# A change to a kernel

A Trainium2 kernel in Tile. Each change is traced through the code before it is run; then its result is given, and at the end why.

## The inputs

From the reference program:

~~~python
D_MODEL = 1024
BATCH = 1
SEQ = 512
DEPTH = 1
D_RNN = 1024
RNN_BLOCKS = 4
RNN_BW = D_RNN // RNN_BLOCKS
CONV_W = 4
LRU_C = 8.0
ATT_GROUPS = ((128, 1), (512, 4), (2048, 16))
N_GROUPS = len(ATT_GROUPS)
ATT_HEADS = 8
ATT_HEAD_DIM = 64
ATT_W = ATT_HEADS * ATT_HEAD_DIM
ATT_BLOCK = 128
OFF_XR = 0
OFF_YR = OFF_XR + D_RNN
OFF_Q = OFF_YR + D_RNN
OFF_K = OFF_Q + N_GROUPS * ATT_W
OFF_V = OFF_K + N_GROUPS * ATT_W
OFF_GA = OFF_V + N_GROUPS * ATT_W
OFF_GB = OFF_GA + D_MODEL
N_IN = OFF_GB + D_MODEL
N_EXPERTS = 32
TOP_K = 4
D_FF = D_MODEL
SWIGLU_ALPHA = 1.702
SWIGLU_LIMIT = 7.0
MOE_BLOCK = 128
PLE_DIM = 256
ALPHA = (2.0 * DEPTH) ** 0.25
BETA = (8.0 * DEPTH) ** -0.25
LN_EPS = 1e-5
kernel_name = 'hybrid_rglru_dilated_attn_moe_deepnorm'
_first_inputs = setup_inputs
_narrow_inputs = setup_inputs
~~~

The reference program's inputs, by name, type and shape:

~~~text
x: float32 [1, 512, 1024]
p: float32 [1, 1, 512, 256]
w_in: float32 [1, 1024, 8704]
conv_w: float32 [1, 4, 1024]
conv_b: float32 [1, 1024]
w_rg: float32 [1, 4, 256, 256]
b_rg: float32 [1, 1024]
w_ig: float32 [1, 4, 256, 256]
b_ig: float32 [1, 1024]
lru_lambda: float32 [1, 1024]
w_rnn_out: float32 [1, 1024, 1024]
w_att_out: float32 [1, 512, 1024]
w_out: float32 [1, 1024, 1024]
ln1_g: float32 [1, 1024]
ln1_b: float32 [1, 1024]
w_router: float32 [1, 1024, 32]
b_router: float32 [1, 32]
w_gate: float32 [1, 32, 1024, 1024]
b_gate: float32 [1, 32, 1024]
w_up: float32 [1, 32, 1024, 1024]
b_up: float32 [1, 32, 1024]
w_down: float32 [1, 32, 1024, 1024]
b_down: float32 [1, 32, 1024]
ln2_g: float32 [1, 1024]
ln2_b: float32 [1, 1024]
w_ple: float32 [1, 256, 1024]
w_ple_gate: float32 [1, 1024, 1024]
b_ple_gate: float32 [1, 1024]
ln3_g: float32 [1, 1024]
ln3_b: float32 [1, 1024]
~~~

## The kernel

This version passes the check below. Parts that the changes do not touch are left out, as marked.

~~~python
import math
from collections import deque
from contextlib import ExitStack
import concourse.bass as bass
import concourse.tile as tile
from concourse import mybir
from concourse.masks import make_identity
F32 = mybir.dt.float32
F32R = mybir.dt.float32r
BF16 = mybir.dt.bfloat16
I32 = mybir.dt.int32
U32 = mybir.dt.uint32
AF = mybir.ActivationFunctionType
OP = mybir.AluOpType
AX = mybir.AxisListType
PSUM = bass.MemoryType.PSUM
S = 512
D = 1024
KT = D // 128
R = 4
HEADS = 8
NG = 3
AW = 512
OFF_XR, OFF_YR, OFF_Q, OFF_K, OFF_V, OFF_GA, OFF_GB = 0, 1024, 2048, 3584, 5120, 6656, 7680
E = 32
TOP = 4
PLE = 256
SM = 64
ALPHA = 2.0 ** 0.25
EPS = 1e-5
NEG = -1e30
class InOrder:
    def __init__(self, tc, engine):
        self.tc, self.engine, self.on = tc, engine, False
    def __getattr__(self, name):
        method = getattr(self.engine, name)
        def call(*args, **kw):
            ins = method(*args, **kw)
            return self.tc.keep_in_program_order(ins) if self.on else ins
        return call
class TwoBanks:
    def __init__(self, tiles):
        self.tiles = tiles
    def __getitem__(self, key):
        return self.tiles[key[1].start // 512]
def build(tc, a, out):
    nc = tc.nc
    V, A, T = [InOrder(tc, engine) for engine in (nc.vector, nc.scalar, nc.tensor)]
    G = nc.gpsimd
    w_in = a["w_in"][0]
    def hi_lo(hi, lo, src):
        A.activation(hi, src, AF.Copy)
        V.tensor_tensor(lo, src, hi.bitcast(F32), op=OP.subtract)
    def mm3(ps, lhs, rhs, first, last):
        T.matmul(ps, lhs[0], rhs[0], start=first, stop=False)
        T.matmul(ps, lhs[0], rhs[1], start=False, stop=False)
        T.matmul(ps, lhs[1], rhs[0], start=False, stop=last)
    stacks = []
    def stack():
        stacks.append(ExitStack())
        return stacks[-1]
    top = stack()
    const = top.enter_context(tc.tile_pool(name="const", bufs=1))
    ident = const.tile([128, 128], F32, name="ident")
    make_identity(nc, ident)
    dram = top.enter_context(tc.tile_pool(name="dram", bufs=1, space=bass.MemoryType.DRAM))
    tab = dram.tile([S, D], F32, name="tab")
    gtab = dram.tile([S, E], F32, name="gtab")
    ytok = dram.tile([S * TOP, D], F32, name="ytok")
    stab = dram.tile([E // 2 * (128 + SM), 1], I32, name="stab")
    pled = dram.tile([S, D], F32, name="pled")
    phase1 = stack()
    wp = phase1.enter_context(tc.tile_pool(name="w", bufs=2))
    def w_load(parts, kt=KT):
        n = sum(p.shape[1] for p in parts)
        raw = wp.tile([128, kt, n], F32, name="wraw", bufs=2)
        c = 0
        for p in parts:
            m = p.shape[1]
            nc.sync.dma_start(raw[:, :, c:c + m], p.rearrange("(k p) n -> p k n", p=128))
            c += m
        return raw
    def w_split(raw, into=None):
        _, kt, n = raw.shape
        if into is None:
            into = [wp.tile([128, kt, n], F32R, name=name) for name in ("whi", "wlo")]
        hi, lo = into
        for k in range(0, kt, 4):
            c = slice(k, min(k + 4, kt))
            hi_lo(hi[:, c], lo[:, c], raw[:, c])
        return hi, lo
    def w_unit(parts, kt=KT, into=None):
        return w_split(w_load(parts, kt), into)
    def run_units(units):
        ws = [w_unit(*units[0][:2])]
        for n, (_, _, use) in enumerate(units):
            if n + 1 < len(units):
                ws.append(w_unit(*units[n + 1][:2]))
            use(ws[n])
    bgu = const.tile([128, D], F32R, name="bgu")
    bdn = const.tile([128, D], F32R, name="bdn")
    xt_st = stack()
    xtp = xt_st.enter_context(tc.tile_pool(name="xt", bufs=1))
    xth = xtp.tile([128, KT, S], F32R, name="xth")
    xtl = xtp.tile([128, KT, S], F32R, name="xtl")
    x_v = a["x"][0].rearrange("(r i) d -> i r d", r=R)
    out_v = out[0].rearrange("(r i) d -> i r d", r=R)
    def project(ps, w, m, ks=range(KT)):
        c = slice(m * 128, m * 128 + 128)
        for k in ks:
            mm3(ps, (w[0][:, k, c], w[1][:, k, c]), (xth[:, k], xtl[:, k]), k == 0, k == KT - 1)
    o_st = stack()
    op_ = o_st.enter_context(tc.tile_pool(name="o", bufs=1))
    def o_tile(p, dt=F32):
        return op_.tile([128, S], dt, name=f"o{p}", tag=f"o{p}")
    def gh_tile(n, dt=F32):
        return op_.tile([128, 2, S], dt, name=f"gh{n}", tag=f"gh{n}")
    ot = [o_tile(p) for p in range(4)]
    att = stack()
    ap_ = att.enter_context(tc.tile_pool(name="att", bufs=2))
    mk = att.enter_context(tc.tile_pool(name="mask", bufs=1))
    dr = att.enter_context(tc.tile_pool(name="attd", bufs=2, space=bass.MemoryType.DRAM))
    ps_p = att.enter_context(tc.tile_pool(name="psp", bufs=2, space=PSUM))
    ps_s = att.enter_context(tc.tile_pool(name="pss", bufs=2, space=PSUM))
    ps_t = att.enter_context(tc.tile_pool(name="pst", bufs=2, space=PSUM))
    ps_o = att.enter_context(tc.tile_pool(name="pso", bufs=1, space=PSUM))
    mask0 = mk.tile([128, 256], F32, name="mask0")
    mask12 = mk.tile([128, 2, 128], F32, name="mask12")
    with tc.tile_pool(name="mtmp", bufs=1) as mt:
        di = mt.tile([128, 256], I32, name="di")
        G.iota(di, pattern=[[-1, 256]], base=128, channel_multiplier=1)
        df = mt.tile([128, 256], F32, name="df")
        V.tensor_copy(df, di)
        d4 = mt.tile([128, 128], I32, name="d4")
        V.tensor_scalar(d4, di[:, 128:], 3, None, op0=OP.bitwise_and)
        d4f = mt.tile([128, 128], F32, name="d4f")
        V.tensor_copy(d4f, d4)
        t0 = mt.tile([128, 256], F32, name="t0")
# ... lines 139 to 144 left out
    def blk(n):
        return slice(n * 128, n * 128 + 128)
    def cls(r):
        return slice(r, S, R)
    def qkv_items(p, st):
        def cols(off, g, n=128):
            return w_in[:, off + g * AW + p * 128: off + g * AW + p * 128 + n]
        def to_q(g, ps):
            A.activation(st["q"][:, g], ps, AF.Copy)
        def to_k(g, ps):
            A.activation(st["k"][0:64, g, 0], ps[0:64], AF.Copy)
            V.tensor_copy(st["k"][64:128, g, 1], ps[64:128])
        def qk_item(n, ps=None):
            if n == 0:
                st["q"] = ap_.tile([128, NG, S], F32, name="q")
                st["k"] = ap_.tile([128, NG, 2, S], F32, name="k")
# ... lines 161 to 164 left out
            if ps is None:
                if n % 2 == 0:
                    st["w"] = w_unit([cols(off, g) for off, g, _ in todo[n:n + 2]])
                ps = ps_p.tile([128, S], F32, name="pp")
                project(ps, st["w"], n % (st["w"][0].shape[2] // 128))
            todo[n][2](todo[n][1], ps)
        def v0_item(n):
            if n == 0:
                st["w"] = w_unit([cols(OFF_V, 0, 256)])
                st["v0"] = ap_.tile([128, R, 256], F32, name="v0")
            ps = ps_p.tile([128, 2, 256], F32, name="pp")
            for j in range(2):
                c = blk(n + j)
                for k in range(KT):
                    mm3(ps[:, j], (xth[:, k, c], xtl[:, k, c]), (st["w"][0][:, k], st["w"][1][:, k]),
                        k == 0, k == KT - 1)
            A.activation(st["v0"][:, n:n + 2], ps, AF.Copy)
        def v12_item(classes):
            if classes[0] == 0:
                st["w12"] = [w_unit([cols(OFF_V, g, 256)[half * 512:half * 512 + 512] for g in (1, 2)], 4)
                             for half in range(2)]
                st["v12"] = ap_.tile([128, R, 512], F32, name="v12")
            pss = [ps_p.tile([128, 512], F32, name="pp") for _ in classes]
# ... lines 188 to 200 left out
    def gate_items():
        w = []
        def item(c):
            if c % 2 == 0:
                w.append(w_unit([w_in[:, OFF_YR + c * 128:OFF_YR + c * 128 + 256]]))
            ps = ps_p.tile([128, S], F32, name="pp")
            project(ps, w[-1], c % 2)
            A.activation(gh[c // 2][:, c % 2], ps, AF.Gelu_apprx_tanh)
        return [lambda c=c: item(c) for c in range(KT)]
    def att_a(p, n, st):
        if n == 0:
            st["st"] = ap_.tile([128, 2, R, 4], F32, name="st")
            st["u"] = ap_.tile([128, 2, R, 2, 64], F32, name="u")
# ... lines 214 to 216 left out
        s0 = ps_s.tile([128, 2, 256], F32, name="s")
# ... lines 218 to 220 left out
        s12 = ps_s.tile([128, 2, 256], F32, name="s")
# ... lines 222 to 224 left out
        nm = ap_.tile([128, 2, 2], F32, name="nm")
        for side, (s, mask, c) in enumerate(((s0, mask0, lo), (s12, mask12.rearrange("p a b -> p (a b)"), 0))):
            m = ap_.tile([128, 2, 256], F32, name=f"sm{side}")
# ... lines 228 to 235 left out
        if n == R - 1:
            t = st["other"] = ap_.tile([128, 2, R, 4], F32, name="other")
            d = [dr.tile([S, 4], F32, name=f"d{side}") for side in range(2)]
# ... lines 239 to 244 left out
    def att_b(n, sm):
        pts = []
        for side in range(2):
            bs = range(2) if n or side else (1,)
            tp = ps_t.tile([128, 2, 2, 128], F32, name="pt")
# ... lines 250 to 252 left out
            pt = ap_.tile([128, 2, 2, 128], F32, name=f"pt{side}")
# ... lines 254 to 260 left out
    def att_c(p, n, st, pts):
        o = ps_o.tile([128, 2, 2, 64], F32, name="o")
        v0, v12 = [sts[p - p % 2][key] for key in ("v0", "v12")]
        for h in range(2):
            c = p % 2 * 128 + h * 64
            for b in range(2) if n else (1,):
                T.matmul(o[:, 0, h], pts[0][:, h, b], v0[:, n - 1 + b, c:c + 64], start=b == 0 or n == 0, stop=b == 1)
        for h in range(2):
            for g in range(2):
                c = g * 256 + p % 2 * 128 + h * 64
                T.matmul(o[:, 1, h], pts[1][:, h, g], v12[:, n, c:c + 64], start=g == 0, stop=g == 1)
        A.activation(st["u"][:, :, n], o, AF.Copy)
    def att_d(p, st):
        own, other = st["st"], st["other"]
        top_ = ap_.tile([128, 2, R, 2], F32, name="top")
        V.tensor_tensor(top_, own[..., 0:2], other[..., 0:2], op=OP.max)
        e = ap_.tile([128, 2, 2, R, 2], F32, name="e")
        z = ap_.tile([128, 2, R, 2], F32, name="z")
# ... lines 279 to 288 left out
        oT = ps_o.tile([128, S], F32, name="oT")
# ... lines 290 to 306 left out
    for q in range(4):
        for kk in range(2):
            k = 2 * q + kk
            tp = ps_t.tile([128, S], F32, name="pt")
# ... lines 311 to 313 left out
        if q == 0:
            w = w_split(raw[0])
            ps = ps_p.tile([128, S], F32, name="pp")
# ... lines 317 to 348 left out
    mgp = mg_st.enter_context(tc.tile_pool(name="mg", bufs=1, side="right"))
    def mg_tile(j, c, dt=F32):
        return mgp.tile([128, S], dt, name=f"mg{j}_{c}", tag=f"mg{j}_{c}")
# ... lines 352 to 354 left out
    fp = mid.enter_context(tc.tile_pool(name="mid", bufs=2))
    oth = fp.tile([128, 4, S], F32R, name="oth", bufs=1)
    ghh = fp.tile([128, KT, S], F32R, name="ghh", bufs=1)
    otl, ghl = [], []
    mid_ps = stack()
    ps_p = mid_ps.enter_context(tc.tile_pool(name="psp", bufs=4, space=PSUM))
    ps_g = mid_ps.enter_context(tc.tile_pool(name="psg", bufs=4, space=PSUM))
    rnn = stack()
    r1 = rnn.enter_context(tc.tile_pool(name="rnn1", bufs=1))
    rp = rnn.enter_context(tc.tile_pool(name="rnn", bufs=2))
    pr = r1.tile([64, 128], F32, name="pr")
# ... lines 366 to 368 left out
    tp = ps_g.tile([128, 64], F32, name="pg")
    T.transpose(tp, pr, ident[:64, :64])
    par = r1.tile([128, 8, 8], F32, name="par")
    V.tensor_copy(par.rearrange("p j c -> p (j c)"), tp)
    lam = par[:, 7]
    sp = {n: r1.tile([128, 8], F32, name="sp_" + n) for n in ("z", "d", "w", "w2", "s", "m", "c", "c4")}
# ... lines 375 to 390 left out
    def rnn_in(n, w):
        xc[n] = rp.tile([128, 2, S], F32, name="xc")
        xcs[n] = [rp.tile([128, 2, S], F32R, name=name, bufs=1) for name in ("xch", "xcl")]
        for m in range(2):
            c = 2 * n + m
            ps = ps_p.tile([128, S], F32, name="pp")
            project(ps, w, m)
            xr = rp.tile([128, S + 3], F32, name="xr")
# ... lines 399 to 405 left out
    def rnn_out(n, w):
        r, g, q = [rp.tile([128, 2, S], F32, name="t_" + k, bufs=1) for k in "rgq"]
        for j, (t, row) in enumerate(((g, 6), (r, 5))):
            for m in range(2):
                c = slice(j * 256 + m * 128, j * 256 + m * 128 + 128)
                ps = ps_g.tile([128, S], F32, name="pg")
# ... lines 412 to 434 left out
    def gate(j, u, w):
        for m in range(2):
            ps = ps_p.tile([128, S], F32, name="pp")
            project(ps, w, m)
            A.activation(gates[j][2 * u + m], ps, AF.Sigmoid)
    def cols(w, u):
        return [w[:, u * 256:u * 256 + 256]]
# ... lines 442 to 452 left out
    bt = bt_st.enter_context(tc.tile_pool(name="bt", bufs=1))
    braw = bt.tile([128, 2, D], F32, name="braw")
# ... lines 455 to 467 left out
    lor = bt.tile([128, D], F32R, name="lor")
# ... lines 469 to 473 left out
    zero = bt.tile([128, D], F32, name="zero")
# ... lines 475 to 477 left out
    none = bt.tile([128, stab.shape[0] // 128], I32, name="none")
    G.memset(none, S * TOP)
    G.dma_start(stab.rearrange("(p n) o -> p (n o)", p=128), none)
    def branch(w, u, src, g, after):
        kt = len(src[1])
        for m in range(2):
            c = slice(m * 128, m * 128 + 128)
            ps = ps_p.tile([128, S], F32, name="pp")
            for k in range(kt):
                mm3(ps, (w[0][:, k, c], w[1][:, k, c]), (src[0][:, k], src[1][k]), k == 0, k == kt - 1)
            V.tensor_tensor(g[2 * u + m], g[2 * u + m], ps, op=OP.mult)
            after(2 * u + m)
    def merge(c):
        g = fp.tile([128, S], F32, name="g")
        V.tensor_tensor(g, gates[0][c], gates[1][c], op=OP.add)
        mgh[c], mgl[c] = [mg_tile(j, c, F32R) for j in range(2)]
        hi_lo(mgh[c], mgl[c], g)
    units = []
    for u in range(4):
# ... lines 497 to 506 left out
    w3 = ring.enter_context(tc.tile_pool(name="w3", bufs=1))
    wr_p = ring.enter_context(tc.tile_pool(name="ring", bufs=2))
    mo = stack()
    mp = mo.enter_context(tc.tile_pool(name="moe1", bufs=1))
    slots = {"wraw": (wp, 2), "ring": (wr_p, 4), "ringb": (wr_p, 2)}
    order = deque(["ring"] * 4 + ["ring2"] * 2 + ["wraw"] * 2)
    w_n = [0]
    def w_pair(shape):
        w_n[0] += 1
        pool = w3 if w_n[0] % 3 == 0 else wp
        return [pool.tile(shape, F32R, name=name) for name in ("whi", "wlo")]
    def slot(tag, shape, dt=F32):
        pool, m = slots[tag]
        return pool.tile(shape, dt, name=tag, tag=tag, bufs=m)
    def next_slot(shape):
        order.rotate(-1)
        return slot(order[-1], shape)
    mats, regs = {}, {}
    srcs = {"g": a["w_gate"][0], "u": a["w_up"][0], "d": a["w_down"][0]}
    loads = deque([(0, "g"), (0, "u")])
    for e in range(E):
        loads += [(e + 1, "g"), (e, "d"), (e + 1, "u")] if e < E - 2 else []
    loads += [(E - 1, "g"), (E - 1, "u"), (E - 2, "d")]
    loads = deque((e, k, q) for e, k in loads for q in range(4))
    perm = mp.tile([1, E], I32, name="perm")
    def load_next(n=4):
        for _ in range(min(n, len(loads))):
            e, k, q = loads.popleft()
            t = next_slot([128, 2, D])
            if e and e not in regs:
                regs[e] = nc.values_load(perm[0:1, e:e + 1], engines=[mybir.EngineType.SP], min_val=0, max_val=E - 1,
                                         skip_runtime_bounds_check_because="a permutation of the experts")
            src = srcs[k][bass.ds(regs[e], 1)].rearrange("o (p k) f -> p (o k) f", k=KT) if e else \
                srcs[k][0].rearrange("(p k) f -> p k f", k=KT)
            nc.sync.dma_start(t, src[:, 2 * q:2 * q + 2])
            mats[e, k, q] = t
    x1_st = stack()
    x1p = x1_st.enter_context(tc.tile_pool(name="x1", bufs=1))
    rt = x1_st.enter_context(tc.tile_pool(name="rt", bufs=2))
    acc = mp.tile([128, R, D], F32, name="acc")
    x1 = acc
    epst = mp.tile([128, 1], F32, name="epst")
    V.memset(epst, EPS)
    ps_r = ps_g
    def bcast(ap, shape):
        return ap.to_broadcast(shape)
    def row(src):
        return src.rearrange("(o d) -> o d", o=1)
    def norm(pool, x, st, g, b):
        mv = pool.tile([128, 2], F32, name="mv", bufs=2)
        V.bn_aggr(mv, st)
        rs = pool.tile([128, 1], F32, name="rs", bufs=2)
        A.activation(rs, mv[:, 1:2], AF.Sqrt, bias=epst)
        V.scalar_tensor_tensor(x, x, mv[:, 0:1], g, op0=OP.subtract, op1=OP.mult)
        V.reciprocal(rs, rs)
        V.scalar_tensor_tensor(x, x, rs, b, op0=OP.mult, op1=OP.add)
    ln1 = x1p.tile([128, 2, D], F32, name="ln1")
# ... lines 564 to 567 left out
    st1 = x1p.tile([128, R, 4, 6], F32, name="st1")
    wro = x1p.tile([128, KT, E], F32, name="wro")
    nc.sync.dma_start(wro, a["w_router"][0].rearrange("(p k) e -> p k e", k=KT))
    bro = x1p.tile([E, 1], F32, name="bro")
    nc.sync.dma_start(bro, a["b_router"][0].rearrange("(e o) -> e o", o=1))
    ie = x1p.tile([128, E], F32, name="ie")
    G.iota(ie, pattern=[[1, E]], base=0, channel_multiplier=0, allow_small_or_imprecise_dtypes=True)
    ip = mp.tile([128, 1], F32, name="ip")
    G.iota(ip, pattern=[[0, 1]], base=0, channel_multiplier=1, allow_small_or_imprecise_dtypes=True)
    ip2 = mp.tile([128, 1], F32, name="ip2")
    V.tensor_scalar(ip2, ip, 63.5, -64.0, op0=OP.is_gt, op1=OP.mult)
    V.tensor_tensor(ip2, ip2, ip, op=OP.add)
    two = mp.tile([128, SM], F32, name="two")
    V.tensor_tensor(two, ident[:, 0:SM], ident[:, SM:128], op=OP.add)
    first = mp.tile([128, 1], F32R, name="first")
    V.memset(first.bitcast(F32), 0.0)
    V.memset(first.bitcast(F32)[0:1], 1.0)
    pick = mp.tile([128, E], F32R, name="pick")
    V.memset(pick.bitcast(F32), 0.0)
    pickb = {k: mp.tile([128, E], F32R, name="pick_" + k) for k in "gu"}
    for t in pickb.values():
        V.memset(t.bitcast(F32), 0.0)
    half = x1p.tile([E, E // 2, 2], F32, name="half")
    V.memset(half[:, :, 0], 1.0)
    V.memset(half[:, :, 1], 0.5)
    selb = mp.tile([128, 128], F32R, name="selb")
    V.memset(selb.bitcast(F32)[96:128], 0.0)
    V.memset(selb.bitcast(F32)[96:98], 1.0)
    mT = x1p.tile([E, S], F32, name="mT")
    one = x1p.tile([E, 1], F32, name="one")
    V.memset(one, 1.0)
    eidx = x1p.tile([E, 1], F32, name="eidx")
    V.tensor_scalar(eidx, ip[0:E], 0.25, None, op0=OP.add)
    own = x1p.tile([E, 1], F32, name="own")
    V.scalar_tensor_tensor(own, ident[0:E, 0:1], -1e5, ip[0:E], op0=OP.mult, op1=OP.add)
    gst = mp.tile([96, S], F32R, name="gst")
    cum = mp.tile([128, S], F32R, name="cum")
    V.memset(cum.bitcast(F32), 0.0)
    gd = mp.tile([128, R, E], F32, name="gd")
    ohs = mp.tile([128, R, TOP, E], F32, name="ohs")
    evs = mp.tile([128, R, TOP], F32, name="evs")
    picks = []
    def route(r):
        c = slice(r * 128, r * 128 + 128)
        xt1 = rt.tile([128, KT, 128], F32, name="xt1", bufs=1)
        xv = x1[:, r].rearrange("p (q k) -> p k q", k=KT)
        for j in range(2):
            tp = ps_r.tile([128, 4, 128], F32, name="pg")
            for k in range(4):
                T.transpose(tp[:, k], xv[:, 4 * j + k], ident)
            if j:
                V.tensor_copy(xt1[:, 4 * j:4 * j + 4], tp)
            else:
                A.activation(xt1[:, 4 * j:4 * j + 4], tp, AF.Copy)
        lp = ps_r.tile([E, 128], F32, name="pg")
        for k in range(KT):
            T.matmul(lp, wro[:, k], xt1[:, k], start=k == 0, stop=k == KT - 1)
        lT = rt.tile([E, 128], F32, name="lT")
        A.activation(lT, lp, AF.Identity, bias=bro)
        lq = ps_r.tile([128, E], F32, name="pg")
        T.transpose(lq, lT, ident[:E, :E])
        lg = rt.tile([128, E], F32, name="lg")
        V.tensor_copy(lg, lq)
        v8 = rt.tile([128, 8], F32, name="v8", bufs=R)
        i8 = rt.tile([128, 8], U32, name="i8")
        V.max(v8, lg)
        V.max_index(i8, v8, lg)
        idf = rt.tile([128, TOP], F32, name="idf")
        V.tensor_copy(idf, i8[:, :TOP])
        sh = [128, TOP, E]
        oh = ohs[:, r]
        V.tensor_tensor(oh, bcast(ie[:, None, :], sh), bcast(idf[:, :, None], sh), op=OP.is_equal)
        mm = rt.tile([128, E], F32, name="mm")
        V.tensor_reduce(mm, oh.rearrange("p k e -> p e k"), axis=AX.X, op=OP.add)
        tq = ps_r.tile([E, 128], F32, name="pg")
        T.transpose(tq, mm, ident)
        V.tensor_copy(mT[:, c], tq)
        picks.append(v8)
    def weigh(r):
        v8, oh, ev = picks[r], rt.tile([128, TOP, E], F32, name="oh"), evs[:, r]
        sh = [128, TOP, E]
        nv = rt.tile([128, 1], F32, name="nv")
        V.tensor_scalar(nv, v8[:, 0:1], -1.0, None, op0=OP.mult)
        es = rt.tile([128, 1], F32, name="es")
        A.activation(ev, v8[:, :TOP], AF.Exp, bias=nv, accum_out=es)
        V.reciprocal(es, es)
        V.tensor_scalar(ev, ev, es, None, op0=OP.mult)
        V.tensor_tensor(oh, ohs[:, r], bcast(ev[:, :, None], sh), op=OP.mult)
        V.tensor_reduce(gd[:, r], oh.rearrange("p k e -> p e k"), axis=AX.X, op=OP.add)
        A.dma_start(gtab[r * 128:r * 128 + 128], gd[:, r])
    def small(e):
        return e % 2 == 1
    def on_chip(e):
        return e >= E - 2
    sel, wts, poss = {}, {}, {}
    def index(e, cb):
        T.matmul(cb, bcast(pick[:, e:e + 1] if e else first, [128, 128]), cum, start=True, stop=True)
        pos = mp.tile([128, 1], F32, name="pos", bufs=2)
        V.tensor_scalar(cb, cb, ip2 if small(e) else ip, None, op0=OP.is_le, op1=OP.add, accum_out=pos)
        sel[e] = mp.tile([128, 1], I32, name="idx", bufs=4)
        V.tensor_copy(sel[e], pos)
    def fetch(into, src, idx, n=128):
        G.indirect_dma_start(out=into[:n], out_offset=None, in_=src,
                             in_offset=bass.IndirectOffsetOnAxis(ap=idx[:n], axis=0),
                             bounds_check=src.shape[0] - 1, oob_is_err=False)
    def gather(e):
        idx = sel[e] if e in sel else toks[:, e:e + 1]
        if small(e):
            fetch(xgs, tab, idx, SM)
        else:
            fetch(xg, tab, idx)
        if on_chip(e):
            wtg = mp.tile([128, E], F32, name="wtg", bufs=2)
            G.memset(wtg, 0.0)
            fetch(wtg, gtab, idx)
            wts[e] = wtg
    wo = []
    for u in range(4):
        into = w_pair([128, KT, 256]) if u < 3 else [slot("ring", [128, KT, 256], F32R) for _ in range(2)]
        wo.append(w_unit(cols(a["w_out"][0], u), into=into))
    pw = w_unit([a["w_ple"][0]], kt=2, into=[slot("ringb", [128, 2, D], F32R) for _ in range(2)])
    p4 = slot("wraw", [128, R, PLE])
    nc.sync.dma_start(p4, a["p"][0, 0].rearrange("(r i) c -> i r c", r=R))
    pT = [x1p.tile([128, 2, S], F32R, name=f"pT{j}") for j in range(2)]
    for k in range(2):
        tp = ps_r.tile([128, S], F32, name="pg")
        for r in range(R):
            T.transpose(tp[:, r * 128:r * 128 + 128], p4[:, r, k * 128:k * 128 + 128], ident)
        hi_lo(pT[0][:, k], pT[1][:, k], tp)
    load_next(2)
    for r in range(R):
        t = slice(r * 128, r * 128 + 128)
        for u in range(4):
            c = slice(u * 256, u * 256 + 256)
            ps = ps_p.tile([128, 256], F32, name="pp")
# ... lines 703 to 712 left out
    mr = mr_st.enter_context(tc.tile_pool(name="mr", bufs=2, side="right"))
    slots["ring2"] = (mr, 2)
    xg = mr.tile([128, D], F32, name="xg", bufs=1)
    G.memset(xg, 0.0)
    xgs = mr.tile([128, D], F32, name="xgs", bufs=1)
    G.memset(xgs, 0.0)
    load_next(6)
    for r in range(R - 1):
        weigh(r)
# ... lines 722 to 724 left out
    index(0, ps_r.tile([128, S], F32, name="pg"))
    gather(0)
    def col(name):
        return x1p.tile([E, 1], F32, name=name)
    n_e = cum.bitcast(F32)[0:E, S - 1:S]
    key, keyq, rank, pos_e, t16 = [col(n) for n in ("key", "keyq", "rank", "pos_e", "t16")]
    cap = mp.tile([E, 1], F32, name="cap")
    ones = x1p.tile([E, 128], F32, name="ones")
    V.memset(ones, 1.0)
    V.tensor_scalar(key, n_e, 32.0, own, op0=OP.mult, op1=OP.subtract)
    V.tensor_scalar(keyq, key, 0.25, None, op0=OP.add)
    def across(v, n):
        dg = x1p.tile([E, E], F32, name="dg", bufs=2)
        V.tensor_scalar(dg, ident[:E, :E], v, None, op0=OP.mult)
        ps = ps_r.tile([n, E], F32, name="pg")
        T.matmul(ps, ones[:, 0:n], dg, start=True, stop=True)
        return ps
    jk = x1p.tile([E, E], F32, name="jk")
    V.tensor_scalar(jk, across(key, E), keyq, None, op0=OP.is_gt, op1=OP.add, accum_out=rank)
    V.tensor_scalar(t16, rank, E / 2 - 0.5, None, op0=OP.is_gt)
    V.tensor_scalar(pos_e, t16, float(1 - E), None, op0=OP.mult)
# ... lines 746 to 749 left out
    tq = ps_r.tile([1, E], F32, name="pg")
    T.matmul(tq, eidx, pk, start=True, stop=True)
    V.tensor_copy(perm, tq)
    hv = half.rearrange("e a b -> e (a b)")
# ... lines 754 to 757 left out
    tq = ps_r.tile([1, E], F32, name="pg")
    T.transpose(tq, t16, ident[:E, :E])
    big = mp.tile([1, 1], F32, name="big")
    V.tensor_reduce(big, tq, axis=AX.X, op=OP.max)
    V.tensor_scalar(big, big, 0.0, None, op0=OP.max)
    bigi = mp.tile([1, 1], I32, name="bigi")
    V.tensor_copy(bigi, big)
    rows = mp.tile([128, 3, E], F32, name="rows")
# ... lines 766 to 770 left out
    for r in range(R):
        c = slice(r * 128, r * 128 + 128)
        for j in range(2):
            h = slice(512 * j, 512 * j + 512)
            ps = ps_p.tile([128, 512], F32, name="pp")
# ... lines 776 to 782 left out
    mw = wk_st.enter_context(tc.tile_pool(name="mw", bufs=2))
    ps_g = wk_st.enter_context(tc.tile_pool(name="psg", bufs=1, space=PSUM))
    ps_u = wk_st.enter_context(tc.tile_pool(name="psu", bufs=1, space=PSUM))
    ps_y = wk_st.enter_context(tc.tile_pool(name="psy", bufs=2, space=PSUM))
    ps_t = wk_st.enter_context(tc.tile_pool(name="pst", bufs=1, space=PSUM))
    HS = [slice(0, 512), slice(512, 1024)]
    def numbers(t):
        G.iota(t, pattern=[[1, S]], base=0, channel_multiplier=0, allow_small_or_imprecise_dtypes=True)
        return t
    def turned(src):
        v = src.rearrange("p (q k) -> p k q", k=KT)
        tp = ps_t.tile([128, KT, 128], F32, name="pt")
        for k in range(KT):
            T.transpose(tp[:, k], v[:, k], ident)
        return tp
    def homes(name, n, whole=False):
        pool = mw if n else mr
        return [pool.tile([128, KT, 128], F32 if whole else F32R, name=name + p, bufs=1) for p in ("h" if whole else "hl")]
    def into_homes(into, tp, j):
        c = slice(4 * j, 4 * j + 4)
        if len(into) == 1:
            A.activation(into[0][:, c], tp[:, c], AF.Copy)
        else:
            hi_lo(into[0][:, c], into[1][:, c], tp[:, c])
    def turn(name, src, n, whole=False):
        tp, into = turned(src), homes(name, n, whole)
        for j in range(2):
            into_homes(into, tp, j)
        return into
    def halves(name, src, pool):
        t = pool.tile([128, KT, 128], F32R, name=name, bufs=1)
        hi_lo(t[:, :, 0:SM], t[:, :, SM:], src)
        return [t]
    def fold(ps):
        s = mw.tile([128, KT, 128], F32, name="gs", bufs=1)
        for j, h in enumerate(HS):
            A.activation(s[:, :, j * 64:j * 64 + 64], ps[:, h].rearrange("p (q k) -> p k q", k=KT), AF.Copy)
        def to_psum():
            tp = ps_t.tile([128, KT, SM], F32, name="pt")
            for k in range(KT):
                T.matmul(tp[:, k], s[:, k], two, start=True, stop=True)
            return tp
        return to_psum
    pairs = {}
    to_split = deque(key for e, k in [(0, "g")] + [u for e in range(E - 1) for u in (
        ((e, "u"), (e + 1, "g"), (e, "d")) if e < E - 2 else ((e, "u"), (e + 1, "g"), (e + 1, "u")))]
        for key in [(e, k, q) for q in range(4)])
    pair_at = deque(["wp", "w3", "wp", "ringb"])
    def split_ahead():
        if to_split and to_split[0] == (E - 3, "d", 0) and "ringb" in pair_at:
            pair_at.remove("ringb")
        if not to_split or len(pairs) >= len(pair_at):
            return
        key = to_split.popleft()
        at = pair_at[0]
        pair_at.rotate(-1)
        shape = [128, 2, D]
        if at == "ringb":
            pair = [slot("ringb", shape, F32R) for _ in range(2)]
        else:
            pair = [{"wp": wp, "w3": w3}[at].tile(shape, F32R, name=name) for name in ("whi", "wlo")]
        hi_lo(*pair, mats.pop(key))
        pairs[key] = pair
        load_next(1)
    def products(ps, key, terms, first):
        q = key[2]
        for kk in range(2):
            k = 2 * q + kk
            for n, (x, w) in enumerate(terms):
                for h in HS:
                    T.matmul(ps[:, h], x[:, k], w[:, kk, h], start=first and k == 0 and n == 0,
                             stop=k == KT - 1 and n == len(terms) - 1)
    def terms3(lhs, hi, lo):
        return ((lhs[0], hi), (lhs[0], lo)) + tuple((x, hi) for x in lhs[1:])
    def bias_row(ps, e, kind):
        for h in HS:
            T.matmul(ps[:, h], bcast(pickb[kind][:, e:e + 1], [128, 128]), bgu[:, h], start=True, stop=False)
    def times(ps, lhs, e, k, pre={}, post={}):
        bias = k in "gu"
        if bias:
            bias_row(ps, e, k)
        for q in range(4):
            for task in pre.get(q, ()):
                task()
            split_ahead()
            products(ps, (e, k, q), terms3(lhs, *pairs.pop((e, k, q))), not bias)
            for task in post.get(q, ()):
                task()
    def times_whole(ps, lhs, key, between=None):
        for q in range(4):
            products(ps, (*key, q), ((lhs[0].bitcast(F32), mats.pop((*key, q))),), True)
            load_next(1)
            if between:
                between(q)
    def times_over(ps, lhs, k):
        for q in range(4):
            hi, lo = [slot("ringb", [128, 2, D], F32R) for _ in range(2)]
            for kk, part in enumerate(mats.pop((-1, k, q))):
                hi_lo(hi[:, kk], lo[:, kk], part)
            products(ps, (-1, k, q), terms3(lhs, hi, lo), True)
    C7 = 7.0 / (1.0 + math.exp(-1.702 * 7.0))
    xT, sg, hT, ys, psd, tps, ups = {}, {}, {}, {}, {}, {}, {}
    def x_turn(e):
        tps[e] = turned(xgs if small(e) else xg)
    def x_homes(e, j):
        if j == 0 and on_chip(e):
            wt = mw.tile([128, 1], F32, name="wt")
            junk = mw.tile([128, E], F32, name="oh", bufs=1)
            V.scalar_tensor_tensor(junk, rows[:, 0], float(e), wts[e], op0=OP.is_equal, op1=OP.mult, accum_out=wt)
            wts[e] = wt
            position(e)
        if small(e):
            if j == 0:
                xT[e] = halves("xh", tps.pop(e)[:, :, 0:SM], mw)
        else:
            if j == 0:
                xT[e] = homes("x", 0)
            into_homes(xT[e], tps[e], j)
    def gate_out(e):
        ps = psd.pop((e, "g"))
        if small(e):
            ups[e, "g"] = fold(ps)
            return
        sg[e] = mw.tile([128, D], F32, name="sg", bufs=1)
        for h in HS:
            A.activation(sg[e][:, h], ps[:, h], AF.Gelu_apprx_sigmoid)
    def gate_fold(e):
        tps[e] = ups.pop((e, "g"))()
    def gelu(e):
        sg[e] = mw.tile([128, KT, SM], F32, name="sg", bufs=1)
        A.activation(sg[e], tps.pop(e), AF.Gelu_apprx_sigmoid)
    def up_out(e, j):
        ps, s, h = psd[e, "u"], sg[e], HS[j]
        V.tensor_scalar(ps[:, h], ps[:, h], 8.0, -6.0, op0=OP.min, op1=OP.max)
        V.scalar_tensor_tensor(s[:, h], s[:, h], C7, ps[:, h], op0=OP.min, op1=OP.mult)
    def h_turn(e):
        psd.pop((e, "u"))
        tps[e] = turned(sg.pop(e))
    def h_homes(e, j):
        if j == 0:
            hT[e] = homes("h", 1, e == E - 2)
        into_homes(hT[e], tps[e], j)
    def up_fold(e):
        tps[e] = ups.pop((e, "u"))()
    def up_in(e):
        ups[e, "u"] = fold(psd.pop((e, "u")))
    def up_small(e):
        tp, t = tps.pop(e), sg[e]
        V.tensor_scalar(tp, tp, 8.0, -6.0, op0=OP.min, op1=OP.max)
        V.scalar_tensor_tensor(t, t, C7, tp, op0=OP.min, op1=OP.mult)
    def h_small(e):
        hT[e] = halves("hh", sg.pop(e), mw)
    def store(e, y, n):
        G.indirect_dma_start(out=ytok, out_offset=bass.IndirectOffsetOnAxis(ap=slotn[:n, e:e + 1], axis=0),
                             in_=y, in_offset=None, bounds_check=S * TOP - 1, oob_is_err=False)
    def result(e):
        ps = psd.pop((e, "d"))
        if small(e):
            y, low = [mw.tile([SM, D], F32, name=name, bufs=1) for name in ("yh", "gs")]
# ... lines 942 to 946 left out
        else:
            y = mw.tile([128, D], F32, name="yh", bufs=1)
# ... lines 949 to 951 left out
    def finish(ps, pos, wt, iS, names=("yh", "gs", "xh")):
        yh, yl, put = [mw.tile([128, n], F32R, name=name, bufs=1) for name, n in zip(names, (D, D, S))]
        V.tensor_scalar(put, iS, pos, None, op0=OP.is_equal)
        for h in HS:
            A.activation(yh[:, h], ps[:, h], AF.Copy, scale=wt)
            V.scalar_tensor_tensor(yl[:, h], ps[:, h], wt, yh[:, h].bitcast(F32), op0=OP.mult, op1=OP.subtract)
        return yh, yl, put
    def down_whole(e, between):
        if e == E - 1:
            ps = ps_g.tile([128, D], F32, name="pg")
            names = ("yh", "gs", "xh")
        else:
            ps = TwoBanks([ps_y.tile([128, 512], F32, name="py") for _ in range(2)])
            names = ("hh", "hl", "sg")
        times_whole(ps, hT.pop(e), (e, "d"), between)
        ys[e] = finish(ps, poss[e], wts[e], iS, names)
    def place(ps, e, r, h, first, last):
        yh, yl, put = ys[e]
        c = slice(r * 128, r * 128 + 128)
        T.matmul(ps, put[:, c], yh[:, h], start=first, stop=False)
        T.matmul(ps, put[:, c], yl[:, h], start=False, stop=last)
    got = {}
    def bring(r, k):
        n = r * TOP + k
        if n % 2 == 0:
            got[n // 2] = slot(("ringb", "ring")[n // 2 % 2], [128, 2, D])
            G.dma_start(got[n // 2], ytok.rearrange("(r i k) d -> r i k d", r=R, k=TOP)[r][:, k:k + 2])
    def add(r, k):
        n = r * TOP + k
        V.scalar_tensor_tensor(acc[:, r], got[n // 2][:, n % 2], evs[:, r, k:k + 1], acc[:, r], op0=OP.mult, op1=OP.add)
    srow = mp.tile([128, R * TOP], I32, name="srow")
    rown = mp.tile([128, R * TOP], I32, name="rown")
    G.iota(rown.rearrange("p (r k) -> p r k", r=R), pattern=[[128 * TOP, R], [1, TOP]], base=0, channel_multiplier=TOP)
    slotn = mp.tile([128, E], I32, name="slotn")
    toks = mp.tile([128, E], I32, name="toks")
    def token_rows():
        cT, far, where = [mw.tile([128, R, E], F32, name=name, bufs=1) for name in ("xh", "hl", "hh")]
        yrow = mw.tile([128, R * TOP], F32, name="gpos", bufs=1)
        tq = ps_y.tile([128, R, E], F32, name="py")
# ... lines 991 to 1003 left out
    def fill(n):
        ins = G.indirect_dma_start(out=stab, out_offset=bass.IndirectOffsetOnAxis(ap=srow[:, n:n + 1], axis=0),
                             in_=rown[:, n:n + 1], in_offset=None, bounds_check=stab.shape[0] - 1, oob_is_err=False)
        tc.declare_no_dep(ins.ins, group="fills", reason="no two choices share a slot")
        tc.add_to_no_dep_group("fills", ins.ins)
    def slot_rows():
        v = stab.rearrange("(j c) o -> c (j o)", c=128 + SM)
        pairs_ = slotn.rearrange("p (j t) -> p j t", t=2)
        G.dma_start(pairs_[:, :, 0], v[0:128])
        for rows_ in (slice(0, SM), slice(SM, 128)):
            G.dma_start(pairs_[rows_, :, 1], v[128:])
    def slot_tokens():
        V.tensor_scalar(toks, slotn, 2, None, op0=OP.logical_shift_right)
    def position(e):
        poss[e] = mp.tile([128, 1], F32, name="pos", bufs=2)
        V.tensor_copy(poss[e], toks[:, e:e + 1])
    def turned_gates():
        tq = ps_y.tile([E, S], F32, name="py")
        for r in range(R):
            T.transpose(tq[:, r * 128:r * 128 + 128], gd[:, r], ident)
        A.activation(gst[0:E], tq, AF.Copy)
        A.activation(gst[E:2 * E], tq, AF.Copy)
        V.tensor_tensor(gst[2 * E:3 * E], tq, gst[0:E].bitcast(F32), op=OP.subtract)
    most = nc.values_load(bigi[0:1, 0:1], min_val=0, max_val=S,
                          skip_runtime_bounds_check_because="a count of tokens")
    with tc.If(most > 0):
        cumd = dram.tile([E, S], F32, name="cumd")
        eyed = dram.tile([E, E], F32, name="eyed")
        capd = dram.tile([E, 1], F32, name="capd")
# ... lines 1033 to 1035 left out
        sl, sl0 = [mw.tile([128, 1], F32, name=name, bufs=1) for name in ("sl", "sl0")]
        V.tensor_copy(sl0, ip)
        with tc.For_i(0, (S - SM) // 128 + 1, 1):
            with tc.For_i(0, E, 1) as e:
                de = bass.ds(e, 1)
                cb = mw.tile([128, S], F32, name="hl", bufs=1)
# ... lines 1042 to 1044 left out
                pos = mw.tile([128, 1], F32, name="gpos", bufs=1)
                V.tensor_scalar(cb, cb, sl, None, op0=OP.is_le, op1=OP.add, accum_out=pos)
                idx = mw.tile([128, 1], I32, name="gidx", bufs=1)
                V.tensor_copy(idx, pos)
                fetch(xg, tab, idx)
                wtg = mw.tile([128, E], F32, name="gwtg", bufs=1)
                V.memset(wtg, 0.0)
                fetch(wtg, gtab, idx)
                oh = mw.tile([128, E], F32, name="oh", bufs=1)
                nc.sync.dma_start(oh, eyed[de].to_broadcast([128, E]))
                wt = mw.tile([128, 1], F32, name="gwt", bufs=1)
# ... lines 1056 to 1058 left out
                h = mw.tile([128, D], F32, name="sg", bufs=1)
                for k, bias in (("g", "b_gate"), ("u", "b_up"), ("d", None)):
                    src = srcs[k][de].rearrange("o (p k) f -> p (o k) f", k=KT)
                    for q in range(4):
                        mats[-1, k, q] = [mw.tile([128, D], F32, name=name, bufs=1) for name in ("xh", "gs")]
                        for kk, t in enumerate(mats[-1, k, q]):
                            G.dma_start(t, src[:, 2 * q + kk])
                    ps = {"g": ps_g, "u": ps_u, "d": ps_g}[k].tile([128, D], F32, name={"g": "pg", "u": "pu", "d": "pg"}[k])
                    times_over(ps, lhs, k)
                    if bias:
                        br = mw.tile([128, D], F32, name="yh", bufs=1)
# ... lines 1070 to 1078 left out
                ys[-1] = finish(ps, pos, wt, numbers(mw.tile([128, S], F32, name="hl", bufs=1)))
                for r in range(R):
                    for c in HS:
                        ps = ps_y.tile([128, 512], F32, name="py")
# ... lines 1083 to 1089 left out
    for _ in range(2):
        split_ahead()
# ... lines 1092 to 1094 left out
    index(1, ps_y.tile([128, S], F32, name="py"))
    gather(1)
    split_ahead()
    def direct(e):
        index(e, ps_y.tile([128, S], F32, name="py"))
    def plan(*tasks):
        by = {}
        for q, task, *args in tasks:
            by.setdefault(q, []).append(lambda task=task, args=args: task(*args))
        return by
    def gate_mm(e, pre, post):
        psd[e, "g"] = ps_g.tile([128, D], F32, name="pg")
        times(psd[e, "g"], xT[e], e, "g", pre, post)
    def up_mm(e, pre, post):
        psd[e, "u"] = ps_u.tile([128, D], F32, name="pu")
        times(psd[e, "u"], xT.pop(e), e, "u", pre, post)
    def down_mm(e, pre, post):
        psd[e, "d"] = TwoBanks([ps_y.tile([128, 512], F32, name="py") for _ in range(2)])
        times(psd[e, "d"], hT[e], e, "d", pre, post)
        del hT[e]
    def scale(q):
        V.tensor_scalar(acc[:, q], acc[:, q], ALPHA, None, op0=OP.mult)
    def first_rows():
        for _ in range(2):
            order.remove("ring")
    gate_mm(0, {}, plan((0, direct, 2), (0, gather, 2), (1, token_rows), *[(1, fill, n) for n in range(R * TOP)],
                        (2, direct, 3), (3, turned_gates)))
    gate_out(0)
    for e in range(E - 1):
# ... lines 1124 to 1131 left out
        pre.append((2, x_homes, f, 0))
        if not small(f):
            pre.append((3, x_homes, f, 1))
        post = [t for t in post if len(t) < 3 or t[2] < E]
        if last:
            post += [(q, bring, n // TOP, n % TOP) for q in range(4) for n in (2 * q, 2 * q + 1)]
            pre.append((0, first_rows))
        up_mm(e, plan(*pre), plan(*post))
# ... lines 1140 to 1153 left out
        if small(f):
            post.append((1, gate_fold, f))
            pre.append((3, gelu, f))
        if not last:
            down_mm(e, plan(*pre), plan(*post))
        else:
# ... lines 1160 to 1162 left out
    WG = [128, KT, 256]
    wg = []
    wgv = a["w_ple_gate"][0].rearrange("(p k) n -> p k n", k=KT)
    loads += [(E - 1, "d", q) for q in range(4)]
    load_next(2)
    for u in range(4):
        t = w3.tile(WG, F32, name=("whi", "wlo")[u]) if u < 2 else slot("ring2", WG)
        nc.sync.dma_start(t, wgv[:, :, u * 256:u * 256 + 256])
        wg.append(t)
        if u == 1:
            load_next(2)
    def ln_rows(names, tag):
        t = slot(tag, [128, 2, D])
        for j, name in enumerate(names):
            nc.sync.dma_start(t[:, j], bcast(row(a[name][0]), [128, D]))
        return t[:, 0], t[:, 1]
    def rows_of(src, tag):
        got = []
        for r in range(R):
            if r % 2 == 0:
                t = slot(tag, [128, 2, D])
            nc.sync.dma_start(t[:, r % 2], src[r * 128:r * 128 + 128])
            got.append(t[:, r % 2])
        return got
    lns = []
    def wg_split(u):
        if u < 2:
            pair = [wp.tile(WG, F32R, name=name) for name in ("whi", "wlo")]
        elif u == 2:
            pair = [w3.tile(WG, F32R, name=name) for name in ("whi", "wlo")]
        else:
            pair = [slot("wraw", WG, F32R) for _ in range(2)]
        hi_lo(*pair, wg[u])
        wg[u] = pair
    def in_down(q):
        if q == 0:
            up_fold(E - 1)
        if q == 1:
            up_small(E - 1)
            hT[E - 1] = halves("xh", sg.pop(E - 1), mr)
            wg_split(0)
        if q == 3:
            wg_split(1)
        if q > 1:
            for k in (2 * q - 4, 2 * q - 3):
# ... lines 1208 to 1211 left out
    sums = [ps_u.tile([128, D], F32, name="pu"), TwoBanks([ps_y.tile([128, 512], F32, name="py") for _ in HS])]
    def bias_rows(ps, r, h):
        T.matmul(ps, gst[:, r * 128:r * 128 + 128], bdn[0:96, h], start=True, stop=False)
        place(ps, E - 2, r, h, False, False)
    tiny = mp.tile([128, 1], F32, name="tiny")
    def in_last(q):
        if q < 2:
            for h in HS:
                bias_rows(sums[q][:, h], q, h)
        if q == 1:
            lns.append(ln_rows(("ln2_g", "ln2_b"), "ringb"))
        if q > 1:
            wg_split(q)
        if q == 2:
            A.activation(tiny, epst, AF.Sqrt)
        for n in (2 * q, 2 * q + 1):
            add(2 + n // TOP, n % TOP)
    down_whole(E - 1, in_last)
    scratch = slot("ring", [128, 2, D])
    plev = rows_of(pled, "ring")
    lns.append(ln_rows(("ln3_g", "ln3_b"), "ring2"))
    part = mp.tile([128, 2, R, 2], F32, name="part")
    rest = mp.tile([128, 2, R, 3], F32, name="rest")
    st3 = mp.tile([128, 4, 6], F32, name="st3")
    def place_last(r):
        if r == 2:
            sums.append(ps_g.tile([128, D], F32, name="pg"))
        elif r == 3:
            sums.append(TwoBanks([ps_y.tile([128, 512], F32, name="py") for _ in HS]))
        for h in HS:
            ps = sums[r][:, h]
            if r > 1:
                bias_rows(ps, r, h)
            place(ps, E - 1, r, h, False, True)
    def mean(r, n):
        nm = rest[:, n, r, 0:1]
        V.tensor_tensor(nm, part[:, n, r, 0:1], part[:, n, r, 1:2], op=OP.add)
        V.tensor_scalar(nm, nm, -1.0 / D, None, op0=OP.mult)
    def add_sums(r):
        for j, h in enumerate(HS):
            V.tensor_tensor_reduce(acc[:, r, h], acc[:, r, h], sums[r][:, h], 1.0, 0.0, OP.add, OP.add,
                                   part[:, 0, r, j:j + 1])
        mean(r, 0)
    def norm_a(r, n):
        nm, sq, rs = [rest[:, n, r, j:j + 1] for j in range(3)]
        A.activation(scratch[:, 0], acc[:, r], AF.Square, bias=nm, accum_out=sq)
        V.scalar_tensor_tensor(scratch[:, 1], acc[:, r], nm, lns[n][0], op0=OP.add, op1=OP.mult)
    def norm_b(r, n):
        sq, rs = [rest[:, n, r, j:j + 1] for j in (1, 2)]
        A.activation(rs, sq, AF.Sqrt, scale=1.0 / D, bias=epst)
        V.reciprocal(rs, rs)
        V.scalar_tensor_tensor(acc[:, r], scratch[:, 1], rs, lns[n][1], op0=OP.mult, op1=OP.add)
    def columns(r, u, ps, x):
        hi, lo = wg[u]
        T.matmul(ps, selb[96:128], bdn[96:128, u * 256:u * 256 + 256], start=True, stop=False)
        for k in range(KT):
            mm3(ps, (x[0][:, k], x[1][:, k]), (hi[:, k], lo[:, k]), False, k == KT - 1)
    def embed(r, ps, c, g, **kw):
        A.activation(g[:, c], ps, AF.Sigmoid)
        V.tensor_tensor(g[:, c], g[:, c], plev[r][:, c], op=OP.mult)
        V.scalar_tensor_tensor(acc[:, r, c], acc[:, r, c], ALPHA, g[:, c], op0=OP.mult, op1=OP.add, **kw)
    def embed_block(r):
        g = mw.tile([128, D], F32, name="sg", bufs=1)
        for j, h in enumerate(HS):
            embed(r, pss[r][:, h], h, g, accum_out=part[:, 1, r, j:j + 1])
        mean(r, 1)
        norm_a(r, 1)
# ... lines 1279 to 1285 left out
    norm_a(1, 0)
# ... lines 1287 to 1289 left out
    for r in range(R - 1):
        pss.append((ps_g if r % 2 else ps_u).tile([128, D], F32, name="pg" if r % 2 else "pu"))
# ... lines 1292 to 1308 left out
    ps4 = [ps_g.tile([128, D], F32, name="pg"), ps_t.tile([128, D], F32, name="pt")]
    ps4 = [ps[:, 0:256] for ps in ps4 + [ps_y.tile([128, 512], F32, name="py") for _ in range(2)]]
    for u in range(4):
        c = slice(u * 256, u * 256 + 256)
        columns(r, u, ps4[u], xs[r])
        if u == 0:
# ... lines 1315 to 1317 left out
            g = mw.tile([128, D], F32, name="sg", bufs=1)
        embed(r, ps4[u], c, g)
        V.bn_stats(st3[:, u], acc[:, r, c])
    mv = mp.tile([128, 2], F32, name="mv", bufs=2)
    rs = mp.tile([128, 1], F32, name="rs", bufs=2)
# ... lines 1323 to 1332 left out
def kernel(**inputs):
# ... lines 1334 to 1338 left out
    for name, value in inputs.items():
        v = np.ascontiguousarray(value)
        arrays[f"in_{name}_dram"] = v
        args[name] = nc.dram_tensor(f"in_{name}_dram", v.shape, mybir.dt.from_np(v.dtype),
                                    kind="ExternalInput").ap()
    out = nc.dram_tensor("out_0_dram", (1, S, D), F32, kind="ExternalOutput").ap()
# ... lines 1345 to 1349 left out
~~~

## The check

Each version is built for the chip and then run in the instruction-level simulator with its race detector on. The run must end, and the outputs must be finite and agree with the reference within bounds. A version can fail by a data race, a semaphore race, a deadlock, NaN or inf, wrong values, a read of memory that it has not written, or a refusal by the build. The simulator fills memory that was never written with NaN and refuses most reads of bytes that still belong to an earlier tile. Tile gives a tile its slot at its first write; tiles of one tag take their slots in the order in which the code first writes them, while other ready work may be reordered; a deadlock over slots is found when the kernel is built. The race detector takes semaphore waits and drains, with what follows from them, as order. Queue order serves between TensorE's matmuls and transposes, except in the row-tile case below; on another engine it does not order a compute instruction's write after an earlier compute instruction's read, whatever the distance. It also counts as data races, when nothing orders them, two engines on one PSUM bank and 32-partition quadrant, reads included; two matmuls from different row tiles of one tiling mode into one bank and quadrant; and two Pool instructions in which different Q7 cores both read or both write the same 16 partitions, the cores being counted from each operand's start partition. A wait on an engine's compute instruction covers its earlier compute instructions. Most reads of SBUF or PSUM bytes last written under another tensor's name are refused, padding included.

## Change 1, to the kernel above

~~~diff
--- before.py
+++ after.py
@@ -540,6 +540,27 @@
                 srcs[k][0].rearrange("(p k) f -> p k f", k=KT)
             nc.sync.dma_start(t, src[:, 2 * q:2 * q + 2])
             mats[e, k, q] = t
+    pairs = {}
+    to_split = deque(key for e, k in [(0, "g")] + [u for e in range(E - 1) for u in (
+        ((e, "u"), (e + 1, "g"), (e, "d")) if e < E - 2 else ((e, "u"), (e + 1, "g"), (e + 1, "u")))]
+        for key in [(e, k, q) for q in range(4)])
+    pair_at = deque(["wp", "w3", "wp", "ringb"])
+    def split_ahead():
+        if to_split and to_split[0] == (E - 3, "d", 0) and "ringb" in pair_at:
+            pair_at.remove("ringb")
+        if not to_split or len(pairs) >= len(pair_at):
+            return
+        key = to_split.popleft()
+        at = pair_at[0]
+        pair_at.rotate(-1)
+        shape = [128, 2, D]
+        if at == "ringb":
+            pair = [slot("ringb", shape, F32R) for _ in range(2)]
+        else:
+            pair = [{"wp": wp, "w3": w3}[at].tile(shape, F32R, name=name) for name in ("whi", "wlo")]
+        hi_lo(*pair, mats.pop(key))
+        pairs[key] = pair
+        load_next(1)
     x1_st = stack()
     x1p = x1_st.enter_context(tc.tile_pool(name="x1", bufs=1))
     rt = x1_st.enter_context(tc.tile_pool(name="rt", bufs=2))
@@ -717,6 +738,8 @@
     xgs = mr.tile([128, D], F32, name="xgs", bufs=1)
     G.memset(xgs, 0.0)
     load_next(6)
+    for _ in range(2):
+        split_ahead()
     for r in range(R - 1):
         weigh(r)
     route(R - 1)
@@ -823,27 +846,6 @@
                 T.matmul(tp[:, k], s[:, k], two, start=True, stop=True)
             return tp
         return to_psum
-    pairs = {}
-    to_split = deque(key for e, k in [(0, "g")] + [u for e in range(E - 1) for u in (
-        ((e, "u"), (e + 1, "g"), (e, "d")) if e < E - 2 else ((e, "u"), (e + 1, "g"), (e + 1, "u")))]
-        for key in [(e, k, q) for q in range(4)])
-    pair_at = deque(["wp", "w3", "wp", "ringb"])
-    def split_ahead():
-        if to_split and to_split[0] == (E - 3, "d", 0) and "ringb" in pair_at:
-            pair_at.remove("ringb")
-        if not to_split or len(pairs) >= len(pair_at):
-            return
-        key = to_split.popleft()
-        at = pair_at[0]
-        pair_at.rotate(-1)
-        shape = [128, 2, D]
-        if at == "ringb":
-            pair = [slot("ringb", shape, F32R) for _ in range(2)]
-        else:
-            pair = [{"wp": wp, "w3": w3}[at].tile(shape, F32R, name=name) for name in ("whi", "wlo")]
-        hi_lo(*pair, mats.pop(key))
-        pairs[key] = pair
-        load_next(1)
     def products(ps, key, terms, first):
         q = key[2]
         for kk in range(2):
@@ -1087,8 +1089,6 @@
         gather(0)
     for engine in (V, A, T):
         engine.on = True
-    for _ in range(2):
-        split_ahead()
     x_turn(0)
     for j in range(2):
         x_homes(0, j)
@@ -1200,11 +1200,8 @@
         if q == 1:
             up_small(E - 1)
             hT[E - 1] = halves("xh", sg.pop(E - 1), mr)
-            wg_split(0)
-        if q == 3:
-            wg_split(1)
-        if q > 1:
-            for k in (2 * q - 4, 2 * q - 3):
+        if q in (1, 2):
+            for k in (2 * q - 2, 2 * q - 1):
                 add(1, k)
                 bring(3, k)
     up_in(E - 1)
@@ -1218,14 +1215,14 @@
         if q < 2:
             for h in HS:
                 bias_rows(sums[q][:, h], q, h)
+        wg_split(q)
+        if q in (1, 2):
+            for k in (2 * q - 2, 2 * q - 1):
+                add(2, k)
         if q == 1:
             lns.append(ln_rows(("ln2_g", "ln2_b"), "ringb"))
-        if q > 1:
-            wg_split(q)
         if q == 2:
             A.activation(tiny, epst, AF.Sqrt)
-        for n in (2 * q, 2 * q + 1):
-            add(2 + n // TOP, n % TOP)
     down_whole(E - 1, in_last)
     scratch = slot("ring", [128, 2, D])
     plev = rows_of(pled, "ring")
@@ -1283,6 +1280,8 @@
     norm_b(0, 0)
     add_sums(1)
     xs = [turn("x", acc[:, 0], 0)]
+    for k in range(TOP):
+        add(3, k)
     norm_a(1, 0)
     norm_b(1, 0)
     add_sums(2)
~~~

### Trace

1. The diff, hunk by hunk.
- Hunk 1: `pairs`, `to_split`, `pair_at` and `split_ahead` move up to just after `load_next`. The text is unchanged. It touches tags `whi`/`wlo` of `wp` and `w3`, tag `ringb`, `mats` and `load_next(1)`.
- Hunk 2: two `split_ahead()` calls are added after `load_next(6)`, before `weigh(0..2)` and `route(R - 1)`.
- Hunks 3 and 4: the old definitions go, and so do the two calls after `engine.on = True`.
- Hunk 5 (`in_down`): `wg_split(0)` and `wg_split(1)` go. `add(1, k)` and `bring(3, k)` move from q = 2, 3 to q = 1, 2.
- Hunk 6 (`in_last`): `wg_split(q)` runs at every q. `add(2, k)` runs at q = 1, 2, and the adds of row 3 leave.
- Hunk 7: `add(3, k)` for four k comes after `turn("x", acc[:, 0], 0)`.

2. Names in hunk 1. `wp`, `w3`, `slot`, `mats`, `hi_lo` and `load_next` all exist at the new place. `slots["ringb"]` exists. Both early calls happen after `slots["ring2"] = (mr, 2)`, so `next_slot` can serve each tag in `order`. Python finds every name.

3. Slots of the two early splits. `pair_at[0]` is "wp" on the first call and "w3" on the second, so `ringb`, which still holds `pw` for the later loop over r, is not taken. The shape [128, 2, 1024] is 8192 bytes per partition, the same as [128, 8, 256]. The `whi`/`wlo` tiles were last taken by `wo[0..2]`. A new holder waits for the readers of `wo`. The `wo` loop over r and u precedes the calls in the code (its body is partly unprinted), so no reader of `wo` is seen waiting behind them. This closes.

4. The source of the two splits. `key` is (0, "g", 0), then (0, "g", 1). Both were loaded by the first `load_next(2)`, whose e is 0 and whose source is `srcs[k][0]`. `mats.pop` finds both. The copies are Activation and Vector work on SBUF, F32 to F32R, through the same `hi_lo` as elsewhere. This closes.

5. The last line of `split_ahead` is `load_next(1)`. Which load is it? The deque starts `[(0, "g"), (0, "u")]`, which is 2 × 4 = 8 entries. `loads +=` with e = 0 then adds `(1, "g"), (0, "d"), (1, "u")`. The printed calls before this point are `load_next(2)` and `load_next(6)`, 8 in all. So entries 1 to 8 are gone, and the first early split pops entry 9, (1, "g", 0). The count fits `order`, which holds 4 + 2 + 2 = 8 places.

6. With e = 1, `if e and e not in regs` is true. `regs[1] = nc.values_load(perm[0:1, 1:2], engines=[mybir.EngineType.SP], ...)` is therefore traced here, reading 4 bytes of `perm`. Who has written `perm` by now? It is made by `perm = mp.tile([1, E], I32, name="perm")` with no memset after it. Its only printed write is `V.tensor_copy(perm, tq)`, after `T.matmul(tq, eidx, pk, start=True, stop=True)`.

7. Could that write still come first? The copy stands after `route(R - 1)`, `index(0, ...)`, `gather(0)`, `key`, `rank` and `pos_e`. The rank depends on `n_e = cum.bitcast(F32)[0:E, S - 1:S]`, the token counts over all four row blocks. `route(3)` writes the last block of `mT` only after the two new calls. Before them the printed code has only zeroed `cum`, and the order of experts cannot be known there. Dependencies follow the traced order: a read traced before the write becomes something the write must wait for, not the reverse. Reordering of ready work therefore cannot put the copy ahead of the read.

8. In the old code the two calls stood after the `If` block, well after the copy into `perm`, so entry 9 read a filled table. The move removes exactly that order. The second early call pops (1, "g", 1); `regs[1]` then exists, and its DMA uses the same register as a dynamic offset into `w_gate`. `skip_runtime_bounds_check_because` drops the run-time check of the loaded index. The first bad event is the read of `perm` itself: the tile has no written bytes, and not even a first write to give it its slot.

9. Could an unseen line write `perm`? The gaps between its creation and the early calls are 564 to 567, 703 to 712, and a few lines around the `mr` pool. A real permutation could not be formed there, because `route(3)` has not run. The verdict rests on the printed single write.

10. Hunks 5 and 6: `ringb` and `ring` slots. `bring(3, 0)` has n = 12 and takes `ringb` for got[6]; `bring(3, 2)` has n = 14 and takes `ring` for got[7]. Two `ringb` slots hold got[4] and got[6]. In `in_last` at q = 1, `add(2, 0)` and `add(2, 1)` read got[4] before `ln_rows(..., "ringb")` takes that slot. got[6] is not displaced by that tile. Part of `in_down` is unprinted, but the shown order is sound.

11. `wg_split` at each q: q = 0, 1 take the two `wp` pairs. q = 2 takes the `w3` pair, whose old holders wg[0] and wg[1] were read at q = 0 and 1. q = 3 takes two `wraw` slots, as before. No cycle appears.

12. Hunk 7: got[7] sits in `ring` (4 slots). After it come `scratch` and two `plev` tiles, three more, so none of them has to wait for its slot, which it holds until `add(3, 2)` and `add(3, 3)`. The adds write only `acc[:, 3]`, before row 3 is summed in the printed order. Vector both reads and writes that row, and the tile accesses are tracked. No fault is seen.

13. Weighing: the tail changes hold. The early `split_ahead` drags `load_next(1)` into the first load indexed by `perm`, on every schedule and on the first trip. The forecast is a read of never-written memory; the build noticing the unwritten tile first is the lesser alternative.

Verdict before the run: it reads memory that it has not written, or goes out of bounds (chance of passing: 4 in 100).

### Result

The version read memory that it had not written, or went out of bounds.

~~~text
RuntimeError: Attempt to read data for sbuf tensor perm_4069 (id: 383) accessed memory that's potentially conflicting with
  - ghh_2489 (line 357, 
~~~

## Trying a fix

Steps 5 to 7 found it: `perm_4069` (id 383) is the unwritten tile `perm`, and the bytes read at `regs[1]` still count as those of `ghh_2489`, made on line 357; the message is cut there. A repair must split early yet load after `V.tensor_copy(perm, tq)`.

~~~diff
--- before.py
+++ after.py
@@ -546,5 +546,5 @@
         for key in [(e, k, q) for q in range(4)])
     pair_at = deque(["wp", "w3", "wp", "ringb"])
-    def split_ahead():
+    def split_ahead(load=True):
         if to_split and to_split[0] == (E - 3, "d", 0) and "ringb" in pair_at:
             pair_at.remove("ringb")
@@ -561,5 +561,6 @@
         hi_lo(*pair, mats.pop(key))
         pairs[key] = pair
-        load_next(1)
+        if load:
+            load_next(1)
     x1_st = stack()
     x1p = x1_st.enter_context(tc.tile_pool(name="x1", bufs=1))
@@ -740,5 +741,5 @@
     load_next(6)
     for _ in range(2):
-        split_ahead()
+        split_ahead(False)
     for r in range(R - 1):
         weigh(r)
@@ -1090,4 +1091,5 @@
     for engine in (V, A, T):
         engine.on = True
+    load_next(2)
     x_turn(0)
     for j in range(2):
~~~

Entries 9 and 10 are again loaded after the table is filled, in the old order, so `regs[1]` reads written bytes. They take the `ring` slots whose previous loads the early splits have read. The splits themselves need only expert 0. Remaining risks are the two pairs held across the `If` and the moved row-3 adds: `got[7]`, `scratch` and two `plev` tiles fill exactly four `ring` slots, provided that left-out lines take none earlier. Chance of passing: 85 in 100.

The patched version passed the check.

The run confirms the ordering cure, in the simulator only and not on a chip: no load is indexed by `perm` until it is filled, and the two splits stay early. It adds no order that the kernel before the change lacked. Given up is issuing the two loads before the `If`, although the copy into `perm` would already allow it. The forecast's `ring` count leaned on left-out lines; the tail hunks passed only together, so none is proven alone.

## Why change 1 failed

The rule comes from the check: most reads of bytes that still belong to an earlier tile are refused. Tile takes its dependencies in the order of the code, so a read traced before a write is not made to wait for it. Before the change, both calls stood after `V.tensor_copy(perm, tq)`, and that position alone protected the read.

A chip would be harmed too (not run): old bytes would become the expert index of a weight DMA, giving wrong weights or an out-of-range index.

The trace in hindsight. Steps 5 to 7 decided it. Step 13 forecast never-written memory; more exactly, `perm` was unwritten while its bytes still counted as an earlier tile's. The counts hold on recounting: 2 + 6 = 8 loads, 8192 bytes per partition, and n = 12 and 14 giving got[6] and got[7]. Step 9 left the unprinted gaps open; the message settles that nothing there wrote `perm` in time. It also lists lines around the `mr` pool as a further gap, but from line 713 to the early calls nothing is left out. Steps 10 to 12 rested partly on unprinted lines; the patched version keeps those tail changes, and the check accepts them together. No second fault showed.

To carry over. When a helper call moves earlier, follow every side effect in it, here the closing `load_next(1)`: count the queue entries already taken and check that the table indexing the next entry has been written by then.
